# RMS statistics of the GLA output moved into the ScalarE evacuation of each chunk, with the mixed-phase schedule reordered around it

A Trainium2 kernel in raw Bass, reviewed for correctness before it was run.

## The reference

~~~python
import math
import jax, jax.numpy as jnp
from jax import lax
import numpy as np
D_MODEL = 1024
BATCH = 1
SEQ = 512
DEPTH = 1
DEC_BATCH = 1
DEC_SEQ = 64
PAST_LEN = 128
CHUNK = 64
D_MIX = D_MODEL
POOL_WIDTH = D_MIX // 2
POOL_WINDOWS = (2, 4, 8, 16)
POOL_GROUPS = len(POOL_WINDOWS)
POOL_GROUP = POOL_WIDTH // POOL_GROUPS
POOL_HIST = max(POOL_WINDOWS) - 1
GLA_HEADS = 4
GLA_DV = (D_MIX - POOL_WIDTH) // GLA_HEADS
GLA_DK = GLA_DV // 2
GATE_RANK = 16
GATE_NORMALIZER = 16.0
N_IN = POOL_WIDTH + 2 * GLA_HEADS * GLA_DK + 2 * GLA_HEADS * GLA_DV + GATE_RANK
SPLITS = (POOL_WIDTH,
          POOL_WIDTH + GLA_HEADS * GLA_DK,
          POOL_WIDTH + 2 * GLA_HEADS * GLA_DK,
          POOL_WIDTH + 2 * GLA_HEADS * GLA_DK + GLA_HEADS * GLA_DV,
          POOL_WIDTH + 2 * GLA_HEADS * GLA_DK + 2 * GLA_HEADS * GLA_DV)
NUM_EXPERTS = 32
TOP_K = 4
EXPERT_FF = D_MODEL
SWIGLU_LIMIT = 7.0
SWIGLU_ALPHA = 1.702
MOE_BLOCK = 128
LN_EPS = 1e-5
RMS_EPS = 1e-6
kernel_name = "hybrid_pool_gla_moe_stream_step"
def _layer_norm(x, g, b):
    x32 = x.astype(jnp.float32)
    mu = jnp.mean(x32, axis=-1, keepdims=True)
    var = jnp.mean(jnp.square(x32 - mu), axis=-1, keepdims=True)
    return ((x32 - mu) * lax.rsqrt(var + LN_EPS) * g + b).astype(x.dtype)
def _pool_mix(u, hist, pos0, w_pool, pool_scale):
    B, L, _ = u.shape
    ext = jnp.concatenate([hist.astype(u.dtype), u], axis=1)
    ext32 = ext.astype(jnp.float32)
    cs = jnp.concatenate([jnp.zeros((B, 1, POOL_WIDTH), jnp.float32),
                          jnp.cumsum(ext32, axis=1)], axis=1)
    pos = pos0 + jnp.arange(L)
    s0 = POOL_HIST + 1
    means = []
    for gi, w in enumerate(POOL_WINDOWS):
        sl = slice(gi * POOL_GROUP, (gi + 1) * POOL_GROUP)
        s = cs[:, s0:s0 + L, sl] - cs[:, s0 - w:s0 - w + L, sl]
        cnt = jnp.minimum(pos + 1, w).astype(jnp.float32)[None, :, None]
        means.append(s / cnt)
    pooled = jnp.concatenate(means, axis=-1) - u.astype(jnp.float32)
    z = jnp.einsum('blgc,gcd->blgd', pooled.reshape(B, L, POOL_GROUPS, POOL_GROUP),
                   w_pool.astype(jnp.float32)).reshape(B, L, POOL_WIDTH)
    out = (z * pool_scale.astype(jnp.float32)).astype(u.dtype)
    return out, ext[:, -POOL_HIST:].astype(hist.dtype)
def _gla(q, k, v, g, s0):
    B, L, H, dk = q.shape
    dv = v.shape[-1]
    C = CHUNK if L % CHUNK == 0 else L
    n = L // C
    def to_chunks(a):
        return a.astype(jnp.float32).reshape(B, n, C, H, a.shape[-1]).transpose(1, 0, 3, 2, 4)
    mask = jnp.tril(jnp.ones((C, C), dtype=bool))[:, :, None]
    def step(S, inp):
        qc, kc, vc, gc = inp
        b = jnp.cumsum(gc, axis=2)
        diff = b[:, :, :, None, :] - b[:, :, None, :, :]
        decay = jnp.where(mask, jnp.exp(jnp.minimum(diff, 0.0)), 0.0)
        att = jnp.einsum('bhid,bhjd,bhijd->bhij', qc, kc, decay)
        o = jnp.einsum('bhij,bhje->bhie', att, vc) + \
            jnp.einsum('bhid,bhde->bhie', qc * jnp.exp(b), S)
        bl = b[:, :, -1]
        S_new = jnp.exp(bl)[..., None] * S + \
            jnp.einsum('bhjd,bhje->bhde', kc * jnp.exp(bl[:, :, None, :] - b), vc)
        return S_new, o
    S_fin, o = lax.scan(step, s0.astype(jnp.float32),
                        (to_chunks(q), to_chunks(k), to_chunks(v), to_chunks(g)))
    o = o.transpose(1, 0, 3, 2, 4).reshape(B, L, H, dv)
    return o, S_fin.astype(s0.dtype)
def _moe(x2, w_router, b_router, w_gu, b_gu, w_down, b_down):
    N, D = x2.shape
    logits = jnp.dot(x2, w_router).astype(jnp.float32) + b_router.astype(jnp.float32)
    top_val, top_idx = lax.top_k(logits, TOP_K)
    gates = jax.nn.softmax(top_val, axis=-1)
    NK = N * TOP_K
    flat_e = top_idx.reshape(-1)
    flat_tok = jnp.repeat(jnp.arange(N, dtype=jnp.int32), TOP_K)
    order = jnp.argsort(flat_e)
    sorted_e = flat_e[order]
    sorted_tok = flat_tok[order]
    sorted_gate = gates.reshape(-1)[order]
    counts = jnp.bincount(flat_e, length=NUM_EXPERTS)
    padded = ((counts + MOE_BLOCK - 1) // MOE_BLOCK) * MOE_BLOCK
    pad_end = jnp.cumsum(padded)
    pad_start = pad_end - padded
    start = jnp.cumsum(counts) - counts
    dest = pad_start[sorted_e] + (jnp.arange(NK) - start[sorted_e])
    n_blocks = -(-NK // MOE_BLOCK) + NUM_EXPERTS
    m_pad = n_blocks * MOE_BLOCK
    row_tok = jnp.zeros((m_pad,), jnp.int32).at[dest].set(sorted_tok)
    block_start = jnp.arange(n_blocks) * MOE_BLOCK
    block_expert = jnp.minimum(jnp.searchsorted(pad_end, block_start, side='right'),
                               NUM_EXPERTS - 1)
    def block_fn(args):
        e, rows = args
        xb = x2[rows]
        gu = jnp.dot(xb, w_gu[e]) + b_gu[e]
        gate, up = gu[:, :EXPERT_FF], gu[:, EXPERT_FF:]
        gate = jnp.minimum(gate, SWIGLU_LIMIT)
        up = jnp.clip(up, -SWIGLU_LIMIT, SWIGLU_LIMIT)
        hmid = gate * jax.nn.sigmoid(SWIGLU_ALPHA * gate) * (up + 1.0)
        return jnp.dot(hmid, w_down[e]) + b_down[e]
    out_blocks = lax.map(block_fn, (block_expert, row_tok.reshape(n_blocks, MOE_BLOCK)))
    y_rows = out_blocks.reshape(m_pad, D)[dest]
    y = jax.ops.segment_sum(y_rows.astype(jnp.float32) * sorted_gate[:, None],
                            sorted_tok, num_segments=N)
    return y.astype(x2.dtype)
def _layer(x, hist, s0, pos0, w_in, w_pool, pool_scale, w_gate_up, b_gate, gla_norm_w,
           w_out, ln1_g, ln1_b, w_router, b_router, w_gu, b_gu, w_down, b_down, ln2_g, ln2_b):
    B, L, _ = x.shape
    alpha = (2.0 * DEPTH) ** 0.25
    proj = jnp.einsum('bld,de->ble', x, w_in)
    u, q, k, v, r, glr = jnp.split(proj, SPLITS, axis=-1)
    pool_out, new_hist = _pool_mix(u, hist, pos0, w_pool, pool_scale)
    qh = q.reshape(B, L, GLA_HEADS, GLA_DK) * (GLA_DK ** -0.5)
    kh = k.reshape(B, L, GLA_HEADS, GLA_DK)
    vh = v.reshape(B, L, GLA_HEADS, GLA_DV)
    gk = (jnp.einsum('blr,re->ble', glr, w_gate_up) + b_gate).astype(jnp.float32)
    g = (jax.nn.log_sigmoid(gk) / GATE_NORMALIZER).reshape(B, L, GLA_HEADS, GLA_DK)
    o, new_s = _gla(qh, kh, vh, g, s0)
    o = o * lax.rsqrt(jnp.mean(jnp.square(o), axis=-1, keepdims=True) + RMS_EPS) * gla_norm_w
    o = (o.reshape(B, L, GLA_HEADS * GLA_DV) * jax.nn.silu(r.astype(jnp.float32))).astype(x.dtype)
    mix = jnp.einsum('ble,ed->bld', jnp.concatenate([pool_out, o], axis=-1), w_out)
    h = _layer_norm(alpha * x + mix, ln1_g, ln1_b)
    moe_out = _moe(h.reshape(B * L, D_MODEL), w_router, b_router, w_gu, b_gu,
                   w_down, b_down).reshape(B, L, D_MODEL)
    y = _layer_norm(alpha * h + moe_out, ln2_g, ln2_b)
    return y, new_hist, new_s
def setup_inputs(seed: int = 0) -> dict:
    key = jax.random.key(seed)
    ks = jax.random.split(key, 24)
    beta = (8.0 * DEPTH) ** -0.25
    nrm = lambda kk, shape, s: jax.random.normal(kk, shape, jnp.float32) * s
    return {
        "x_prompt": nrm(ks[0], (BATCH, SEQ, D_MODEL), 1.0),
        "x_sample": nrm(ks[1], (DEC_BATCH, DEC_SEQ, D_MODEL), 1.0),
        "state_pool": nrm(ks[2], (DEPTH, DEC_BATCH, POOL_HIST, POOL_WIDTH), 1.0),
        "state_gla": nrm(ks[3], (DEPTH, DEC_BATCH, GLA_HEADS, GLA_DK, GLA_DV), 1.0),
        "w_in": nrm(ks[4], (DEPTH, D_MODEL, N_IN), D_MODEL ** -0.5),
        "w_pool": nrm(ks[5], (DEPTH, POOL_GROUPS, POOL_GROUP, POOL_GROUP), POOL_GROUP ** -0.5),
        "pool_scale": 1.0 + nrm(ks[6], (DEPTH, POOL_WIDTH), 0.02),
        "w_gate_up": nrm(ks[7], (DEPTH, GATE_RANK, GLA_HEADS * GLA_DK), GATE_RANK ** -0.5),
        "b_gate": nrm(ks[8], (DEPTH, GLA_HEADS * GLA_DK), 0.01),
        "gla_norm_w": 1.0 + nrm(ks[9], (DEPTH, GLA_DV), 0.02),
        "w_out": nrm(ks[10], (DEPTH, D_MIX, D_MODEL), beta * D_MIX ** -0.5),
        "ln1_g": 1.0 + nrm(ks[11], (DEPTH, D_MODEL), 0.02),
        "ln1_b": nrm(ks[12], (DEPTH, D_MODEL), 0.01),
        "w_router": nrm(ks[13], (DEPTH, D_MODEL, NUM_EXPERTS), D_MODEL ** -0.5),
        "b_router": nrm(ks[14], (DEPTH, NUM_EXPERTS), 0.01),
        "w_gu": nrm(ks[15], (DEPTH, NUM_EXPERTS, D_MODEL, 2 * EXPERT_FF), D_MODEL ** -0.5),
        "b_gu": nrm(ks[16], (DEPTH, NUM_EXPERTS, 2 * EXPERT_FF), 0.01),
        "w_down": nrm(ks[17], (DEPTH, NUM_EXPERTS, EXPERT_FF, D_MODEL), beta * EXPERT_FF ** -0.5),
        "b_down": nrm(ks[18], (DEPTH, NUM_EXPERTS, D_MODEL), 0.01),
        "ln2_g": 1.0 + nrm(ks[19], (DEPTH, D_MODEL), 0.02),
        "ln2_b": nrm(ks[20], (DEPTH, D_MODEL), 0.01),
    }
def reference(x_prompt, x_sample, state_pool, state_gla, w_in, w_pool, pool_scale, w_gate_up,
              b_gate, gla_norm_w, w_out, ln1_g, ln1_b, w_router, b_router, w_gu, b_gu,
              w_down, b_down, ln2_g, ln2_b):
    xp, xs = x_prompt, x_sample
    bp = x_prompt.shape[0]
    pool_p, gla_p, pool_s, gla_s = [], [], [], []
    for l in range(DEPTH):
        prm = (w_in[l], w_pool[l], pool_scale[l], w_gate_up[l], b_gate[l], gla_norm_w[l],
               w_out[l], ln1_g[l], ln1_b[l], w_router[l], b_router[l], w_gu[l], b_gu[l],
               w_down[l], b_down[l], ln2_g[l], ln2_b[l])
        hist0 = jnp.zeros((bp, POOL_HIST, POOL_WIDTH), state_pool.dtype)
        s0 = jnp.zeros((bp, GLA_HEADS, GLA_DK, GLA_DV), state_gla.dtype)
        xp, hp, sp = _layer(xp, hist0, s0, 0, *prm)
        xs, hs, ss = _layer(xs, state_pool[l], state_gla[l], PAST_LEN, *prm)
        pool_p.append(hp)
        gla_p.append(sp)
        pool_s.append(hs)
        gla_s.append(ss)
    y_prompt, y_sample = xp, xs
    new_state_pool_prompt = jnp.stack(pool_p)
    new_state_gla_prompt = jnp.stack(gla_p)
    new_state_pool_sample = jnp.stack(pool_s)
    new_state_gla_sample = jnp.stack(gla_s)
    return (y_prompt, y_sample, new_state_pool_prompt, new_state_gla_prompt,
            new_state_pool_sample, new_state_gla_sample)
_drawn_inputs = setup_inputs
def setup_inputs(seed=0):
    import zlib
    import numpy as np
    out = dict(_drawn_inputs(seed))
    spreads = {}
    factors = {'pool_scale': 2.768,
     'b_gate': 7.911,
     'b_router': 2.938,
     'b_gu': 8.0,
     'b_down': 8.0,
     'ln2_g': 2.834,
     'ln2_b': 5.898}
    for name, (base, spread) in spreads.items():
        noise = np.random.default_rng([zlib.crc32(name.encode()), seed]).standard_normal(out[name].shape)
        drawn = base * np.exp(spread * noise) if base else spread * noise
        out[name] = __import__('jax').numpy.asarray(drawn.astype(out[name].dtype))
    for name, factor in factors.items():
        out[name] = (out[name] * factor).astype(out[name].dtype)
    return out
~~~

## The kernel before

This version passed the check below.

Parts that the change does not touch are left out, as marked.

~~~python
import concourse.bass as bass
from concourse import mybir
from contextlib import ExitStack
F32 = mybir.dt.float32
I32 = mybir.dt.int32
U32 = mybir.dt.uint32
F16 = mybir.dt.float16
ALU = mybir.AluOpType
ACT = mybir.ActivationFunctionType
AX = mybir.AxisListType
P = 128
D = 1024
KT = D // P
PROMPT, SAMPLE = 512, 64
TOK = PROMPT + SAMPLE
TILES = 5
ROWS = [P, P, P, P, SAMPLE]
CHUNK = 64
NCH = TOK // CHUNK
HEADS, DK, DV = 4, 64, 128
HIST = 15
GROUPS = 4
RANK = 16
SEG_S = 16 + PROMPT
EXTW = SEG_S + 16 + SAMPLE
E = 32
TOPK = 4
FF = 1024
BLK = 96
MAXB = -(-TOK // BLK)
SLOT = 4096
RING = 8
PER = 6
UNROLL = 4
ALPHA = 2.0 ** 0.25
LN_EPS, RMS_EPS = 1e-5, 1e-6
GATE_NORM = 16.0
LIMIT, SWISH = 7.0, 1.702
W_UP, X_UP = 1024.0, 256.0
ROW_BUFS = 4
BUFS = 8
DOWN = 1.0 / (W_UP * X_UP)
CLAMP = 80.0 * GATE_NORM
def build(nc, x_prompt, x_sample, state_pool, state_gla, w_in, w_pool, pool_scale, w_gate_up,
# ... lines 45 to 47 left out
    with ExitStack() as ctx:
        def sem(name):
            return ctx.enter_context(nc.semaphore(name))
        ring = ctx.enter_context(nc.sbuf_tensor("ring", [P, RING * SLOT], F32))
        work = ctx.enter_context(nc.sbuf_tensor("work", [P, 20408], F32))
        bank = [ctx.enter_context(nc.psum_tensor(f"bank{i}", [P, 512], F32)) for i in range(4)]
        wide = [ctx.enter_context(nc.psum_tensor(f"wide{i}", [P, 1024], F32)) for i in range(2)]
        banks = bank + [wide[0][:, 0:512], wide[0][:, 512:1024], wide[1][:, 0:512],
                        wide[1][:, 512:1024]]
        h_dram = nc.dram_tensor("h_rows", (TOK, D), F32, kind="Internal").ap()
        acc_dram = nc.dram_tensor("acc_rows", (TOK + BLK, D), F32, kind="Internal").ap()
# ... lines 59 to 82 left out
        A = cursor[0]
# ... lines 84 to 88 left out
        G = take(2 * TOK).rearrange("p (m t) -> p m t", m=2)
        B = take(2 * TOK).rearrange("p (m t) -> p m t", m=2)
        X = take(2 * TOK).rearrange("p (m t) -> p m t", m=2)
# ... lines 92 to 96 left out
        wp_sb = take(GROUPS * P).rearrange("p (g d) -> p g d", g=GROUPS)
        causal = take(CHUNK)[0:CHUNK, :]
        rcnt = take(GROUPS * 16).rearrange("p (g t) -> p g t", g=GROUPS)
        S_in = take(HEADS * DV)[0:DK, :].rearrange("p (h e) -> p h e", h=HEADS)
        decay = take(HEADS * NCH)[0:DK, :].rearrange("p (h c) -> p h c", h=HEADS)
        stats = take(64)
        spare = take(512)
        sq_at = dec_at + TILES * 512
        state_rows = take(1024)[0:HIST, :].rearrange("p (s c) -> p s c", s=2)
        xn = ring[:, 6 * SLOT:6 * SLOT + TILES * D].rearrange("p (t d) -> p t d", t=TILES)
# ... lines 107 to 112 left out
        keep = ring[:, tail7 + 1344:tail7 + 1344 + TOK]
        S_samp = ring[0:DK, 6 * SLOT + 7680:8 * SLOT].rearrange("p (h e) -> p h e", h=HEADS)
        v64 = ring[0:CHUNK, 8192:8192 + NCH * 512].rearrange("p (c e) -> p c e", c=NCH)
        kbln = ring[0:CHUNK, 12800:15104].rearrange("p (c n) -> p c n", c=NCH)
        S_pp = [ring[0:DK, 15104 + 512 * i:15616 + 512 * i].rearrange("p (h e) -> p h e", h=HEADS)
                for i in range(2)]
        kd = ring[0:DK, 0:2304].rearrange("p (h t) -> p h t", h=HEADS)
        qd = ring[0:DK, 3584:5888].rearrange("p (c h t) -> p c h t", c=NCH, h=HEADS)
        qb = ring[0:DK, 5888:8192].rearrange("p (h t) -> p h t", h=HEADS)
        kblT = ring[:, 2304:3456].rearrange("p (m t) -> p m t", m=2)
        pool_a, pool_b = [ring[:, 3584 - (i + 1) * EXTW:3584 - i * EXTW] for i in range(2)]
# ... lines 124 to 194 left out
        att_ready, att_out = sem("att_ready"), sem("att_out")
        o_ready, o_out = sem("o_ready"), sem("o_out")
        su_ready, s_done = sem("su_ready"), sem("s_done")
        gates_done = sem("gates_done")
        ms_ready, rms_ready = sem("ms_ready"), sem("rms_ready")
        o_norm, oT_ready = sem("o_norm"), sem("oT_ready")
        oT_hi, oT_out = sem("oT_hi"), sem("oT_out")
# ... lines 202 to 214 left out
        hot_ready, table_ready, rows_known = sem("hot_ready"), sem("table_ready"), sem("rows_known")
        table_copied, pad_found = sem("table_copied"), sem("pad_found")
        gathered = [sem(f"gathered{i}") for i in range(2)]
        gT_ready, gT_hi, gT_out = sem("gT_ready"), sem("gT_hi"), sem("gT_out")
        hi_done, unit_used = sem("hi_done"), sem("unit_used")
        gate_free, gate_min = sem("gate_free"), sem("gate_min")
        up_free, up_clip, sig_done, gate_up = sem("up_free"), sem("up_clip"), sem("sig_done"), sem("gate_up")
        hm_done, out_ready = sem("hm_done"), sem("out_ready")
        scattered = sem("scattered")
        passed = sem("passed")
        ov_setup, ov_known, ov_pick = sem("ov_setup"), sem("ov_known"), sem("ov_pick")
        acc_out, ln2_in = sem("acc_out"), sem("ln2_in")
        y_done, y_stored = sem("y_done"), sem("y_stored")
        N_SMALL, N_LATER = 6, 4
        PIECES = [("qk", 512, 4, 2), ("v", 1024, 5, 3), ("u", 0, 0, 4), ("r", 1536, 1, 5)]
        KINDS = [piece[0] for piece in PIECES]
        def parts(p):
            at = PIECES[p][3] * SLOT
            return [ring[:, at + i * SLOT // 2:at + (i + 1) * SLOT // 2].bitcast(F16)
                    .rearrange("p (k n) -> p k n", k=KT) for i in range(2)]
        units = [("qk", m, a, n) for m in range(4) for a, n in ((0, 512), (512, 64))]
        units += [("glr", 0, 0, 512), ("glr", 0, 512, 64)]
        units += [("gk", m, a, n) for m in range(2) for a, n in ((0, 512), (512, 64))]
        units += [("v", t, t * P, ROWS[t]) for t in range(TILES)]
        units += [("u", m, a, n) for m in range(4) for a, n in ((0, 512), (512, 64))]
        units += [("r", t, t * P, ROWS[t]) for t in range(TILES)]
        END = {k: max(i for i, u in enumerate(units) if u[0] == k) + 1 for k in ("glr", "qk", "gk", "u", "v", "r")}
        CH_ORDER = [0, 8, 1, 2, 3, 4, 5, 6, 7]
        U, R = END["v"], END["u"]
        MIXED = [("kbl", f) for f in range(5)] + [("unit", U), ("unit", U + 1), ("score", 0), ("score", 1)]
        MIXED += [("unit", U + 2), ("unit", U + 3), ("score", 2), ("score", 3), ("score", 4)]
        MIXED += [("unit", U + 4), ("unit", U + 5), ("chunk", 0), ("chunk", 1), ("unit", U + 6), ("unit", U + 7)]
        MIXED += [("chunk", 2), ("unit", R), ("hist", 0)]
        for t in range(3):
            MIXED += [("chunk", 3 + t), ("gate", t), ("unit", R + 1 + t)]
        MIXED += [("chunk", 6), ("gate", 3), ("w_out", 0), ("w_out", 1), ("unit", R + 4), ("chunk", 7), ("gate", 4)]
        MIXED += [("z", i) for i in range(4)] + [("chunk", 8), ("w_out", 2)]
        MIXED += [("z", i) for i in range(4, 8)] + [("w_out", 3), ("norm", 0), ("norm", 1)]
        MIXED += [("w_out", 4), ("w_out", 5), ("norm", 2), ("oT", 0), ("norm", 3), ("oT", 1)]
        MIXED += [("w_out", 6), ("w_out", 7), ("norm", 4), ("oT", 2), ("oT", 3), ("oT", 4)]
        def unit_bank(i):
            return banks[2 + i % 6] if i < END["v"] else banks[6 + i % 2]
        def z_bank(i):
            return banks[2 + i % 2]
        def hold(eng, s, value):
            eng.wait_ge(s, value)
            eng.sem_inc(passed, 1)
        def in_order(eng, s):
            n = [0]
            def step(ins):
                ins.then_inc(s, 1)
                n[0] += 1
                eng.wait_ge(s, n[0])
            return step
        block = ctx.enter_context(nc.Block())
        TURNS = E // UNROLL
        EARLIER = [1, 1, 0, 0, 2, 2, 0, 0]
        def piece_slot(j, i):
            return (j * PER + i + 2) % RING
        def landed(it, j, i):
            return it * 48 + 16 * (EARLIER[piece_slot(j, i)] + (j * PER + i) // RING + 1)
        def landed_again(b, i):
            return b * 16 + 16 * (EARLIER[i] + 1 + 3 * TURNS)
        def unit_done(n, u):
            return n * 16 + (u + 1 + BUFS)
        def down_done(n):
            return n * 2 + 6
        def experts(eng, body):
            with eng.Fori(0, TURNS - 1) as it:
                for j in range(UNROLL):
                    body(it, it * UNROLL + j, j, UNROLL)
            for j in range(UNROLL):
                body(TURNS - 1, (TURNS - 1) * UNROLL + j, j, UNROLL - 1 - j)
        @block.sync
        def _(sp):
# ... lines 290 to 310 left out
            for s in range(2):
                sp.wait_ge(proj_ready, END["ur"[s]])
                sp.dma_start(slot(4 + s, 4, 1024), w_out[0, 512 * s:512 * s + 512, :]
                             .rearrange("(k p) n -> p k n", p=P)).then_inc(slot_in[4 + s], 16)
            sp.wait_ge(gates_done, 1)
# ... lines 316 to 360 left out
        def _(pool):
            step = in_order(pool, pool_order)
            step(pool.memset(ident, 0.0))
            pool.affine_select(out=ident, in_=ident, compare_op=ALU.not_equal, fill=1.0, base=0,
                               pattern=[[-1, P]], channel_multiplier=1).then_inc(made, 1)
            step(pool.memset(ones, 1.0))
            pool.affine_select(out=tri, in_=ones, compare_op=ALU.is_ge, fill=0.0, base=-1,
                               pattern=[[1, P]], channel_multiplier=-1).then_inc(made, 1)
            pool.affine_select(out=causal, in_=ones[0:CHUNK, 0:CHUNK], compare_op=ALU.is_ge, fill=0.0,
                               base=0, pattern=[[1, CHUNK]], channel_multiplier=-1).then_inc(made, 1)
            pool.iota(iota1, pattern=[[1, P]], base=1, channel_multiplier=0,
                      allow_small_or_imprecise_dtypes=True).then_inc(made, 1)
            pool.iota(iota_e, pattern=[[1, E]], base=0, channel_multiplier=0,
                      allow_small_or_imprecise_dtypes=True).then_inc(made, 1)
            step(pool.memset(keep, 1.0))
            pool.memset(keep.rearrange("p (c t) -> p c t", t=CHUNK)[:, :, 0:1], 0.0).then_inc(made, 1)
            pool.memset(rank, 0.0).then_inc(made, 1)
            step(pool.memset(info, 0.0))
            step(pool.memset(info[:, :, :, 1], 1.0))
            for t in range(TILES):
                pool.iota(info[:, t, :, 2], pattern=[[0, E + 1]], base=t * P, channel_multiplier=1,
                          allow_small_or_imprecise_dtypes=True).then_inc(made, 1)
            pool.wait_ge(made, 4)
# ... lines 384 to 386 left out
            step(pool.memset(small[:, 64:80], -0.5))
            step(pool.iota(pad_row, pattern=[[0, 1]], base=TOK, channel_multiplier=1,
                           allow_small_or_imprecise_dtypes=True))
            pool.memset(ext[:, :, 0:16], 0.0).then_inc(made, 1)
# ... lines 391 to 397 left out
            for g in range(GROUPS):
                u = ext[:, g, :]
                src, dst, other = u, pool_a, pool_b
                for k in range(g + 1):
                    d = 1 << k
                    lo = 2 * d - 1
                    step(pool.tensor_tensor(dst[:, lo:], src[:, lo:], src[:, lo - d:EXTW - d], ALU.add))
                    src, dst, other = dst, other, dst
                step(pool.tensor_scalar(dst[:, 16:], src[:, 16:], 1.0 / (2 << g), None, ALU.mult))
# ... lines 407 to 409 left out
            for t in range(TILES):
                n = ROWS[t]
                pool.wait_ge(ms_ready, t + 1)
                pool.tensor_tensor(stats[0:n, 4 * t:4 * t + 4], stats[0:n, 4 * t:4 * t + 4],
                                   small[0:n, 64:68], ALU.pow).then_inc(rms_ready, 1)
            for t in range(TILES):
# ... lines 416 to 429 left out
            pool.wait_ge(layer_end, 4)
            pool.iota(val_e, pattern=[[1, E], [0, MAXB - 1]], base=0, channel_multiplier=0,
                      allow_small_or_imprecise_dtypes=True).then_inc(made, 1)
            pool.iota(val_b, pattern=[[0, E], [BLK, MAXB - 1]], base=BLK, channel_multiplier=0,
                      allow_small_or_imprecise_dtypes=True).then_inc(made, 1)
            def gather(m, q, q2):
# ... lines 436 to 441 left out
            def scatter(n, p):
                pool.wait_ge(out_ready, n + 2)
                hold(pool, scattered, n * 16 + 32)
                pool.indirect_dma_start(acc_dram, bass.IndirectOffsetOnAxis(ap=dst_i[p], axis=0),
                                        orow, None, bounds_check=TOK + BLK - 1,
                                        compute_op=ALU.add).then_inc(scattered, 16)
            def block_io(it, n, j, left):
                if left > 1:
# ... lines 450 to 469 left out
        def _(act):
            def evac_unit(i):
# ... lines 472 to 474 left out
                if kind == "glr":
                    ins = act.activation(glrT[:, a:a + n], pb[0:RANK, 0:n], ACT.Copy, scale=DOWN)
                elif kind == "qk":
                    ins = act.activation(qk[:, m, a:a + n], pb[:, 0:n], ACT.Copy, scale=DOWN)
                elif kind == "gk":
                    act.wait_ge(xT_out, 11)
                    ins = act.activation(G[:, m, a:a + n], pb[:, 0:n], ACT.Identity, bias=auxT[:, m:m + 1])
                elif kind == "u":
                    act.wait_ge(made, 7 + TILES + GROUPS + 2)
                    c = 16 + a if a < PROMPT else SEG_S + 16
# ... lines 485 to 537 left out
            evac(END["gk"] + 2)
            act.wait_ge(qd_done, 1)
            act.activation(G, B, ACT.Exp, scale=1.0 / GATE_NORM).then_inc(b_exp, 1)
            act.wait_ge(last_diff, 1)
            act.activation(X, X, ACT.Exp, scale=-1.0 / GATE_NORM).then_inc(last_exp, 1)
            for i in range(END["gk"] + 3, END["v"]):
                evac(i)
            def evac_kbl(f):
                act.wait_ge(kbl_T, f + 1)
                act.wait_ge(proj_ready, END["v"])
                c0, nc_ = 2 * f, min(2, NCH - 2 * f)
                act.activation(kbln[:, c0:c0 + nc_, :], banks[f % 2][0:CHUNK, 0:256 * nc_]
                               .rearrange("p (c n) -> p c n", n=256), ACT.Copy).then_inc(kbl_out, 1)
            def evac_z(i):
                g, (a, n) = i // 2, ((0, 512), (512, 64))[i % 2]
                act.wait_ge(z_ready, i + 1)
                act.activation(zh[:, g, a:a + n], z_bank(i)[:, 0:n], ACT.Copy,
                               scale=auxT[:, 2 + g:3 + g]).then_inc(z_hi, 1)
            def w_out_hi(k):
                act.wait_ge(slot_in[4 + k // 4], 32)
                if k < 4:
                    act.wait_ge(att_ready, 5)
                    act.wait_ge(kbl_T, 5)
                    if k >= 2:
                        act.wait_ge(pooled, GROUPS)
                else:
                    act.wait_ge(o_ready, NCH)
                act.activation(wo_hi[k], slot(4 + k // 4, 4, 1024)[:, k % 4, :], ACT.Copy, scale=W_UP)\
                   .then_inc(wout_hi, 1)
            def evac_o(i):
                c = CH_ORDER[i]
                act.wait_ge(o_ready, i + 1)
                base = CHUNK * (c % 2)
                act.activation(o_nat[base:base + CHUNK, c // 2, :], banks[4 + i % 2][0:CHUNK, :], ACT.Copy)\
                   .then_inc(o_out, 1)
            def evac_oT(t):
                n = ROWS[t]
                act.wait_ge(oT_ready, t + 1)
                act.activation(oh[:, :, t * P:t * P + n], banks[t % 2][:, 0:4 * P]
                               .rearrange("p (m t) -> p m t", m=4)[:, :, 0:n], ACT.Copy,
                               scale=auxT[:, 6:7]).then_inc(oT_hi, 1)
            for what, i in MIXED:
                if what == "kbl":
                    evac_kbl(i)
                elif what == "unit":
                    evac(i)
                elif what == "chunk":
                    evac_o(i)
                elif what == "z":
                    evac_z(i)
                elif what == "w_out":
                    w_out_hi(i)
                    if i == 3:
                        act.wait_ge(state_rows_out, 1)
                        act.dma_start(pool_prompt[0, 0], state_rows[:, 0, :]).then_inc(states_out, 16)
                        act.dma_start(pool_sample[0, 0], state_rows[:, 1, :]).then_inc(states_out, 16)
                        act.wait_ge(s_done, NCH)
                        act.dma_start(gla_prompt[0, 0].rearrange("h d e -> d h e"), S_pp[0])\
                           .then_inc(states_out, 16)
                        act.dma_start(gla_sample[0, 0].rearrange("h d e -> d h e"), S_samp)\
                           .then_inc(states_out, 16)
                elif what == "oT":
                    evac_oT(i)
            def evac_hT(t):
                n = ROWS[t]
                if t >= 2:
                    act.wait_ge(logit_ready, t - 1)
# ... lines 605 to 608 left out
            for t in range(TILES):
# ... lines 610 to 616 left out
                act.activation(small[0:n, 16:20], small[0:n, 0:4], ACT.Exp, bias=small[0:n, 8:9],
                               accum_out=small[0:n, 20:21]).then_inc(top_exp, 1)
            act.wait_ge(mix_ready, TILES)
            act.dma_start(bd_sb, b_down[0]).then_inc(bd_in, 16)
# ... lines 621 to 676 left out
        def _(pe):
# ... lines 678 to 692 left out
            def unit_out(i):
                kind, m, a, n = units[i]
                if i >= END["v"]:
                    pe.wait_ge(proj_out, i - 1)
                elif i >= 6:
                    pe.wait_ge(proj_out, i - 5)
                pb = unit_bank(i)
                if kind in ("qk", "u"):
                    pe.wait_ge(win_lo, 4 * KINDS.index(kind) + m + 1)
                elif kind in ("v", "r"):
                    pe.wait_ge(win_lo, 4 * KINDS.index(kind) + 4)
                elif kind == "glr":
                    pe.wait_ge(glr_lo, 1)
                if kind == "gk":
# ... lines 707 to 733 left out
            def kbl_tokens(f):
                if f >= 2:
                    pe.wait_ge(kbl_out, f - 1)
                for c in range(2 * f, min(2 * f + 2, NCH)):
                    for m in range(2):
                        last = pe.transpose(banks[f % 2][0:CHUNK, (c % 2) * 256 + m * P:(c % 2) * 256 + (m + 1) * P],
                                            kblT[:, m, c * CHUNK:(c + 1) * CHUNK], ident)
                last.then_inc(kbl_T, 1)
# ... lines 742 to 768 left out
            def chunk(i):
# ... lines 770 to 782 left out
                if i >= 2:
                    pe.wait_ge(o_out, i - 1)
                S = S_in if c == 8 else S_pp[c % 2]
                for h in range(HEADS):
# ... lines 787 to 813 left out
            for what, i in MIXED:
# ... lines 815 to 826 left out
                elif what == "oT":
                    if i == 0:
                        pe.wait_ge(z_out, 8)
                        pe.wait_ge(o_out, NCH)
                        pe.wait_ge(proj_out, END["r"])
                        pe.wait_ge(s_done, NCH)
# ... lines 833 to 912 left out
            up_bank = [bank[3], wide[0][:, 512:1024]]
            def unit(n, u, q):
                half, which = u // 8, (u // 4) % 2
                out, free = ((gate_bank, gate_free), (up_bank, up_free))[which]
# ... lines 917 to 943 left out
            def pe_block(it, n, j, left):
                for u in range(8):
                    unit(n, u, j % 2)
                if left > 1:
                    table(n + 2, n + 2)
                for u in range(8, 16):
                    unit(n, u, j % 2)
                if left > 0:
                    rows(n + 1, (j + 1) % 2, it * 32 + 16 * ((j + 1) // 2 + 1), n + (3 if left > 1 else 2))
# ... lines 953 to 966 left out
            with pe.If(more > 0):
                with pe.Fori(0, more) as b:
# ... lines 969 to 972 left out
                    for u in range(16):
                        unit(b + E, u, 0)
                    down(b + E, [4, 5], [landed_again(b, 4), landed_again(b, 5)])
        @block.vector
        def _(dve):
# ... lines 978 to 1011 left out
            for m in range(2):
                step(dve.tensor_tensor_scan(B[:, m, :], keep, G[:, m, :], 0.0, ALU.mult, ALU.add))
            B3 = B.rearrange("p m (c t) -> p (m c) t", t=CHUNK)
            X3 = X.rearrange("p m (c t) -> p (m c) t", t=CHUNK)
            G4 = G.rearrange("p m (c t) -> p m c t", t=CHUNK)
            mid = B3[:, :, CHUNK // 2 - 1:CHUNK // 2].to_broadcast([P, 2 * NCH, CHUNK])
            end = B3[:, :, CHUNK - 1:CHUNK].to_broadcast([P, 2 * NCH, CHUNK])
            step(dve.tensor_tensor(X3, B3, mid, ALU.subtract))
            dve.tensor_scalar(X, X, CLAMP, -CLAMP, ALU.min, ALU.max).then_inc(mid_diff, 1)
# ... lines 1021 to 1024 left out
            qd_m = qd.rearrange("p c h t -> p h c t")
            q4 = qk[:, 0:2, :].rearrange("p m (c t) -> p m c t", t=CHUNK)
            for half in range(2):
                hp = slice(64 * half, 64 * half + 64)
# ... lines 1029 to 1036 left out
            for half in range(2):
                hp = slice(64 * half, 64 * half + 64)
                step(dve.scalar_tensor_tensor(qb[:, half::2, :], qk[hp, 0:2, :], DK ** -0.5, G[hp, :, :],
                                              ALU.mult, ALU.mult))
                step(dve.tensor_copy(decay[:, half::2, :], G4[hp, :, :, CHUNK - 1]))
            dve.wait_ge(proj_ready, END["v"])
            step(dve.memset(S_pp[0], 0.0))
            dve.nop().then_inc(decayed, 1)
            def mask(f):
                c0, k = 2 * f, min(2, NCH - 2 * f)
                dve.wait_ge(att_ready, f + 1)
                dst = attT[:, c0:c0 + k, :, :].rearrange("p c h i -> p (c h) i")
                src = banks[2 + f % 2][0:CHUNK, 0:256 * k].rearrange("p (a i) -> p a i", i=CHUNK)
                step(dve.tensor_scalar(dst, src, 3e38, -3e38, ALU.min, ALU.max))
                dve.tensor_tensor(dst, dst, causal.unsqueeze(1).to_broadcast([CHUNK, 4 * k, CHUNK]),
                                  ALU.mult).then_inc(att_out, 1)
            def history():
                dve.wait_ge(state_T, 1)
                for st in range(2):
                    step(dve.tensor_copy(state_rows[:, st, :], banks[2 + st][0:HIST, :]))
                dve.nop().then_inc(state_rows_out, 1)
            def silu(t):
                n = ROWS[t]
                dve.wait_ge(proj_out, END["u"] + t + 1)
                step(dve.tensor_tensor(r[0:n, t, :], r[0:n, t, :], sig[0:n, t, :], ALU.mult))
                if t == TILES - 1:
                    dve.nop().then_inc(gates_done, 1)
            def state(i, c):
                S_old, S_new = (S_in, S_samp) if c == 8 else (S_pp[c % 2], S_pp[(c + 1) % 2])
                dve.wait_ge(su_ready, i + 1)
                if i >= 1:
                    dve.wait_ge(o_ready, i)
                for h in range(HEADS):
                    last = dve.scalar_tensor_tensor(S_new[:, h, :], S_old[:, h, :], decay[:, h, c:c + 1],
                                                    banks[i % 2][0:DK, h * DV:(h + 1) * DV], ALU.mult, ALU.add)
                last.then_inc(s_done, 1)
                dve.wait_ge(s_done, i + 1)
            def norm(t):
                n = ROWS[t]
                dve.wait_ge(o_out, {0: 3, 1: 5, 2: 7, 3: 9, 4: 9}[t])
                o = o_nat[0:n, t, :]
                o3 = o.rearrange("p (h e) -> p h e", h=HEADS)
                sq = work[0:n, sq_at:sq_at + 512]
                step(dve.tensor_tensor(sq, o, o, ALU.mult))
                step(dve.tensor_reduce(stats[0:n, 32:36], sq.rearrange("p (h e) -> p h e", h=HEADS), AX.X, ALU.add))
                dve.tensor_scalar(stats[0:n, 4 * t:4 * t + 4], stats[0:n, 32:36], 1.0 / DV, RMS_EPS,
                                  ALU.mult, ALU.add).then_inc(ms_ready, 1)
                step(dve.tensor_tensor(o, o, r[0:n, t, :], ALU.mult))
                dve.wait_ge(rms_ready, t + 1)
                dve.tensor_tensor(o3, o3, stats[0:n, 4 * t:4 * t + 4].unsqueeze(2).to_broadcast([n, HEADS, DV]),
                                  ALU.mult).then_inc(o_norm, 1)
            def z_lo(i):
                g, (a, n) = i // 2, ((0, 512), (512, 64))[i % 2]
                dve.wait_ge(z_hi, i + 1)
                dve.scalar_tensor_tensor(zl[:, g, a:a + n], z_bank(i)[:, 0:n], auxT[:, 2 + g:3 + g],
                                         zh[:, g, a:a + n], ALU.mult, ALU.subtract).then_inc(z_out, 1)
            def w_out_lo(k):
                dve.wait_ge(wout_hi, k + 1)
                dve.scalar_tensor_tensor(wo_lo[k], slot(4 + k // 4, 4, 1024)[:, k % 4, :], W_UP, wo_hi[k],
                                         ALU.mult, ALU.subtract).then_inc(wout_lo, 1)
            def oT_lo(t):
                n = ROWS[t]
                dve.wait_ge(oT_hi, t + 1)
                dve.scalar_tensor_tensor(ol[:, :, t * P:t * P + n], banks[t % 2][:, 0:4 * P]
                                         .rearrange("p (m t) -> p m t", m=4)[:, :, 0:n], auxT[:, 6:7],
                                         oh[:, :, t * P:t * P + n], ALU.mult, ALU.subtract).then_inc(oT_out, 1)
            for what, i in MIXED:
                if what == "score":
                    mask(i)
                elif what == "oT":
                    oT_lo(i)
                elif what == "z":
                    z_lo(i)
                elif what == "w_out":
                    w_out_lo(i)
                elif what == "chunk":
                    state(i, CH_ORDER[i])
                elif what == "hist":
                    history()
                elif what == "gate":
                    silu(i)
                elif what == "norm":
                    norm(i)
            def moments(v, n, t, eps):
                mean = small[0:n, 40 + 2 * (t % 2):42 + 2 * (t % 2)]
                for c in range(2):
                    step(dve.bn_stats(small[0:n, 24 + 6 * c:30 + 6 * c], v[:, 512 * c:512 * c + 512]))
                step(dve.bn_aggr(mean, small[0:n, 24:36]))
                dve.tensor_scalar(small[0:n, 48 + t:49 + t], mean[:, 1:2], eps, None, ALU.add)\
                   .then_inc(var_ready, 1)
            def normalize(v, n, t, g, b, turn):
                step(dve.scalar_tensor_tensor(v, v, small[0:n, 40 + 2 * (t % 2):41 + 2 * (t % 2)], g[0:n, :],
                                              ALU.subtract, ALU.mult))
                dve.wait_ge(std_ready, turn + t + 1)
                return dve.scalar_tensor_tensor(v, v, small[0:n, 48 + t:49 + t], b[0:n, :], ALU.mult, ALU.add)
            def route(t):
                n = ROWS[t]
                logit, top, idx = small[0:n, 0:8], small[0:n, 0:8], small[0:n, 80:88].bitcast(U32)
                lg = stats[0:n, 0:E]
                fi, g4 = small[0:n, 12:16], small[0:n, 16:20]
                dve.wait_ge(logit_ready, t + 1)
                step(dve.tensor_tensor(lg, banks[2][0:n, 0:E], br_sb[0:n, :], ALU.add))
                step(dve.max(top, lg))
                step(dve.tensor_scalar(small[0:n, 8:9], top[:, 0:1], -1.0, None, ALU.mult))
                dve.nop().then_inc(top_done, 1)
                step(dve.max_index(idx, top, lg))
                step(dve.tensor_copy(fi, idx[:, 0:4]))
                mem, gate = member[0:n, t, :], info[0:n, t, 0:E, 0]
                hot_k, gate_k = [work[0:n, sq_at + i * TOPK * E:sq_at + (i + 1) * TOPK * E]
                                 .rearrange("p (k e) -> p k e", e=E) for i in range(2)]
                step(dve.tensor_tensor(hot_k, iota_e[0:n, :].unsqueeze(1).to_broadcast([n, TOPK, E]),
                                       fi.unsqueeze(2).to_broadcast([n, TOPK, E]), ALU.is_equal))
                step(dve.tensor_reduce(mem, hot_k.rearrange("p k e -> p e k"), AX.X, ALU.add))
                dve.wait_ge(top_exp, t + 1)
                step(dve.reciprocal(small[0:n, 21:22], small[0:n, 20:21]))
                step(dve.tensor_scalar(g4, g4, small[0:n, 21:22], 1.0 / ALPHA, ALU.mult, ALU.mult))
                step(dve.tensor_tensor(gate_k, hot_k, g4.unsqueeze(2).to_broadcast([n, TOPK, E]), ALU.mult))
                step(dve.tensor_reduce(gate, gate_k.rearrange("p k e -> p e k"), AX.X, ALU.add))
                dve.nop().then_inc(routed, 1)
            def rank_tile(t):
                n = ROWS[t]
                dve.wait_ge(pos_ready, t + 1)
                step(dve.scalar_tensor_tensor(rank[0:n, t, 0:E], banks[3][0:n, 0:E], 1.0, member[0:n, t, :],
                                              ALU.add, ALU.mult))
                dve.nop().then_inc(ranked, 1)
            dve.wait_ge(ln_in, 32)
            for t in range(TILES):
                n = ROWS[t]
                dve.wait_ge(mix_ready, t + 1)
                v = xn[0:n, t, :]
                dve.scalar_tensor_tensor(v, v, ALPHA / DOWN, wide[t % 2][0:n, :], ALU.mult, ALU.add)\
                   .then_inc(mix_used, 1)
                dve.wait_ge(mix_used, t + 1)
# ... lines 1170 to 1186 left out
            def counts():
                dve.wait_ge(cnt_ready, 1)
                step(dve.tensor_copy(count, banks[3][:, 256:256 + E]))
                for j in range(MAXB - 1):
                    step(dve.tensor_scalar(over[:, :, j], count, float(BLK * (j + 1)), None, ALU.is_gt))
                step(dve.tensor_reduce(n_over[:, 0:1], over.rearrange("p e j -> p (e j)"), AX.X, ALU.add))
                dve.tensor_copy(n_over_i[:, 0:1], n_over[:, 0:1]).then_inc(cnt_done, 1)
                dve.wait_ge(cnt_done, 1)
            def onehot(m, e, first=None):
                if not isinstance(m, int) or m > 0:
                    dve.wait_ge(table_ready, m)
                for t in range(TILES):
# ... lines 1199 to 1202 left out
                    else:
                        last = dve.tensor_scalar(hot[0:n, t, :], iota1[0:n, 0:BLK], first[0:n, :], place,
                                                 ALU.add, ALU.is_equal)
                last.then_inc(hot_ready, 1)
            def rows_of(m, q, last):
# ... lines 1208 to 1215 left out
                dve.wait_ge(pad_found, m + 1)
                dve.scalar_tensor_tensor(dst_i[q], slots[q][:, 2:3], pad_f, slots[q][:, 2:3], ALU.add, ALU.max)\
                   .then_inc(rows_known, 1)
            def act_half(n, half, e):
# ... lines 1220 to 1225 left out
                def tile(b):
                    return b[:, 0:4 * BLK].rearrange("p (c s) -> p c s", c=4)
                dve.scalar_tensor_tensor(g1, tile(gb), DOWN, bias(4 * half), ALU.mult, ALU.add)\
                   .then_inc(gate_free, 1)
                dve.wait_ge(gate_free, n * 2 + (half + 3))
                dve.tensor_scalar(g1, g1, LIMIT, None, ALU.min).then_inc(gate_min, 1)
                dve.wait_ge(unit_used, unit_done(n, 8 * half + 7))
                dve.scalar_tensor_tensor(u1, tile(ub), DOWN, bias(8 + 4 * half), ALU.mult, ALU.add)\
                   .then_inc(up_free, 1)
                dve.wait_ge(up_free, n * 2 + (half + 3))
# ... lines 1236 to 1238 left out
                dve.wait_ge(sig_done, n * 2 + (half + 1))
                dve.scalar_tensor_tensor(u1, u1, 1.0, g1, ALU.add, ALU.mult).then_inc(gate_up, 1)
                dve.wait_ge(gate_up, n * 2 + (half + 1))
                dve.wait_ge(down_read, n * 2 + 4)
# ... lines 1243 to 1282 left out
            with dve.If(more > 0):
# ... lines 1284 to 1286 left out
                dve.wait_ge(ov_setup, 1)
                dve.tensor_tensor_scan(before, val_one, flat, 0.0, ALU.mult, ALU.add).then_inc(ov_setup, 1)
                dve.wait_ge(ov_setup, 2)
                dve.tensor_tensor(before, before, flat, ALU.mult).then_inc(ov_setup, 1)
                dve.wait_ge(ov_setup, 3)
                with dve.Fori(0, more) as b:
                    dve.wait_ge(down_read, down_done(b + (E - 1)))
                    number = iota1[:, bass.ds(b, 1)]
                    for i, val in enumerate((val_e, val_b)):
                        dve.scalar_tensor_tensor(val_one, before, number, val, ALU.is_equal, ALU.mult,
                                                 accum_out=cur[:, i:i + 1]).then_inc(ov_pick, 1)
                        dve.wait_ge(ov_pick, b * 2 + (i + 1))
                    dve.tensor_copy(cur_i, cur).then_inc(ov_known, 1)
# ... lines 1300 to 1318 left out
_INS = ["x_prompt", "x_sample", "state_pool", "state_gla", "w_in", "w_pool", "pool_scale",
        "w_gate_up", "b_gate", "gla_norm_w", "w_out", "ln1_g", "ln1_b", "w_router", "b_router",
        "w_gu", "b_gu", "w_down", "b_down", "ln2_g", "ln2_b"]
_OUTS = [(1, 512, 1024), (1, 64, 1024), (1, 1, 15, 512), (1, 1, 4, 64, 128), (1, 1, 15, 512),
         (1, 1, 4, 64, 128)]
def kernel(**inputs):
# ... lines 1325 to 1329 left out
    for name in _INS:
        a = np.ascontiguousarray(inputs[name])
        arrays[f"in_{name}"] = a
        args.append(nc.dram_tensor(f"in_{name}", a.shape, mybir.dt.from_np(a.dtype), kind="ExternalInput").ap())
    for i, shape in enumerate(_OUTS):
        args.append(nc.dram_tensor(f"out_{i}", shape, F32, kind="ExternalOutput").ap())
# ... lines 1336 to 1339 left out
~~~

## The change

The sum of squares behind the per-head RMS norm is taken while ScalarE evacuates each chunk from PSUM, using Square activations with an accumulator output. This removes a full-width multiply and a reduction per tile from VectorE. A short `mean` step then scales the sums and adds epsilon, so that GpSimd can compute the power early. The shared `MIXED` list is rearranged so that the means, norms and output-weight splits fill gaps between chunks.

~~~diff
--- before.py
+++ after.py
@@ -244,15 +244,15 @@
         MIXED = [("kbl", f) for f in range(5)] + [("unit", U), ("unit", U + 1), ("score", 0), ("score", 1)]
         MIXED += [("unit", U + 2), ("unit", U + 3), ("score", 2), ("score", 3), ("score", 4)]
         MIXED += [("unit", U + 4), ("unit", U + 5), ("chunk", 0), ("chunk", 1), ("unit", U + 6), ("unit", U + 7)]
         MIXED += [("chunk", 2), ("unit", R), ("hist", 0)]
-        for t in range(3):
-            MIXED += [("chunk", 3 + t), ("gate", t), ("unit", R + 1 + t)]
-        MIXED += [("chunk", 6), ("gate", 3), ("w_out", 0), ("w_out", 1), ("unit", R + 4), ("chunk", 7), ("gate", 4)]
-        MIXED += [("z", i) for i in range(4)] + [("chunk", 8), ("w_out", 2)]
-        MIXED += [("z", i) for i in range(4, 8)] + [("w_out", 3), ("norm", 0), ("norm", 1)]
-        MIXED += [("w_out", 4), ("w_out", 5), ("norm", 2), ("oT", 0), ("norm", 3), ("oT", 1)]
-        MIXED += [("w_out", 6), ("w_out", 7), ("norm", 4), ("oT", 2), ("oT", 3), ("oT", 4)]
+        MIXED += [("chunk", 3), ("gate", 0), ("unit", R + 1), ("chunk", 4), ("gate", 1), ("mean", 0), ("w_out", 0)]
+        MIXED += [("unit", R + 2), ("chunk", 5), ("gate", 2), ("w_out", 1), ("unit", R + 3), ("chunk", 6)]
+        MIXED += [("gate", 3), ("mean", 1), ("unit", R + 4), ("chunk", 7), ("gate", 4), ("norm", 0)]
+        MIXED += [("z", i) for i in range(4)] + [("chunk", 8), ("mean", 2), ("mean", 3), ("mean", 4), ("w_out", 2)]
+        MIXED += [("z", i) for i in range(4, 8)] + [("w_out", 3), ("norm", 1)]
+        MIXED += [("oT", 0), ("norm", 2), ("w_out", 4), ("w_out", 5), ("w_out", 6), ("w_out", 7)]
+        MIXED += [("norm", 3), ("oT", 1), ("norm", 4), ("oT", 2), ("oT", 3), ("oT", 4)]
         def unit_bank(i):
             return banks[2 + i % 6] if i < END["v"] else banks[6 + i % 2]
         def z_bank(i):
             return banks[2 + i % 2]
@@ -567,8 +567,11 @@
             def evac_o(i):
                 c = CH_ORDER[i]
                 act.wait_ge(o_ready, i + 1)
                 base = CHUNK * (c % 2)
+                for h in range(HEADS):
+                    act.activation(work[base:base + CHUNK, sq_at:sq_at + DV], banks[4 + i % 2][0:CHUNK, h * DV:(h + 1) * DV],
+                                   ACT.Square, accum_out=stats[base:base + CHUNK, 4 * (c // 2) + h:4 * (c // 2) + h + 1])
                 act.activation(o_nat[base:base + CHUNK, c // 2, :], banks[4 + i % 2][0:CHUNK, :], ACT.Copy)\
                    .then_inc(o_out, 1)
             def evac_oT(t):
                 n = ROWS[t]
@@ -1070,18 +1073,17 @@
                     last = dve.scalar_tensor_tensor(S_new[:, h, :], S_old[:, h, :], decay[:, h, c:c + 1],
                                                     banks[i % 2][0:DK, h * DV:(h + 1) * DV], ALU.mult, ALU.add)
                 last.then_inc(s_done, 1)
                 dve.wait_ge(s_done, i + 1)
+            def mean_square(t):
+                n = ROWS[t]
+                dve.wait_ge(o_out, {0: 3, 1: 5, 2: 7, 3: 9, 4: 9}[t])
+                dve.tensor_scalar(stats[0:n, 4 * t:4 * t + 4], stats[0:n, 4 * t:4 * t + 4], 1.0 / DV, RMS_EPS,
+                                  ALU.mult, ALU.add).then_inc(ms_ready, 1)
             def norm(t):
                 n = ROWS[t]
-                dve.wait_ge(o_out, {0: 3, 1: 5, 2: 7, 3: 9, 4: 9}[t])
                 o = o_nat[0:n, t, :]
                 o3 = o.rearrange("p (h e) -> p h e", h=HEADS)
-                sq = work[0:n, sq_at:sq_at + 512]
-                step(dve.tensor_tensor(sq, o, o, ALU.mult))
-                step(dve.tensor_reduce(stats[0:n, 32:36], sq.rearrange("p (h e) -> p h e", h=HEADS), AX.X, ALU.add))
-                dve.tensor_scalar(stats[0:n, 4 * t:4 * t + 4], stats[0:n, 32:36], 1.0 / DV, RMS_EPS,
-                                  ALU.mult, ALU.add).then_inc(ms_ready, 1)
                 step(dve.tensor_tensor(o, o, r[0:n, t, :], ALU.mult))
                 dve.wait_ge(rms_ready, t + 1)
                 dve.tensor_tensor(o3, o3, stats[0:n, 4 * t:4 * t + 4].unsqueeze(2).to_broadcast([n, HEADS, DV]),
                                   ALU.mult).then_inc(o_norm, 1)
@@ -1114,8 +1116,10 @@
                 elif what == "hist":
                     history()
                 elif what == "gate":
                     silu(i)
+                elif what == "mean":
+                    mean_square(i)
                 elif what == "norm":
                     norm(i)
             def moments(v, n, t, eps):
                 mean = small[0:n, 40 + 2 * (t % 2):42 + 2 * (t % 2)]
~~~

## The check

The check is the build for the chip, then a run in the instruction-level simulator with its race detector on. The run must end, and the outputs must be finite and agree with the reference within bounds. The ways it can end:

A. it passes
B. a data race: two accesses to the same memory (SBUF, PSUM or DRAM) that nothing orders, a PSUM bank conflict among them
C. a semaphore race: a wait that different increments can meet, or an increment or clear that is not ordered with a wait and can change what the wait sees
D. deadlock or hang: instructions wait on each other for ever, whether the build finds the cycle, the simulator stops, or the run times out
E. NaN or inf turns up in an output or on the way
F. wrong values: finite, but they differ from the reference by more than the check allows
G. a read of memory that was never written or still holds another tile's data, or an access out of bounds
H. the build refuses the kernel: no space, an operand or instruction that the hardware rules do not allow, or a check of the builder such as low-precision accumulation
I. the chip stops the program with an error

## The review, before the run

**Scratch at `sq_at` (least trusted place).** Four Squares per chunk write the same `work[base:base + CHUNK, sq_at:sq_at + DV]`, and no semaphore separates them. Chunks 0 and 8 (`CH_ORDER` steps 0 and 1) also share `base` 0. These are write-after-write pairs on one engine, and nobody reads the scratch. ScalarE is a strict FIFO queue (the Trainium skill, "PSUM — Partial Sum Buffer"). The hazard measured in "VectorE: DVE Perf Modes" is a read after a write, which does not occur here. The remaining risk is a detector that demands a semaphore even for same-engine overwrites. Elsewhere the author waits between such writes, for example `step(pool.memset(keep, 1.0))`, but steps nearly everything.

**What else lives at `sq_at`.** The old scratch was first written after `("gate", 4)`; the new one is written from chunk 0. The definition of `dec_at` is hidden. `dec_at + TILES * 512` fits a `[P, TILES, 512]` overlay on G, B and X, which would put the scratch at X[256:384]. X is last used to build `kblT`, before the `kbl` transposes, and ScalarE has waited on `kbl_T` by then. The next user, `hot_k` in `route`, runs on VectorE after `o_out` reached 9.

**`stats`.** ScalarE writes column `4 * (c // 2) + h` on partitions `base..base+63`. Chunks 2t and 2t+1 fill both halves of columns 4t..4t+3. Chunk 8 fills columns 16..19 on partitions 0..63, and tile 4 reads only `n = 64` rows. No unwritten byte is read. The existing Exp already uses `accum_out` without clearing it, so the output overwrites.

**ScalarE to VectorE order.** Only the trailing Copy increments `o_out`, and the Squares precede it in the queue. The old kernel already relied on in-order completion, with `last.then_inc(s_done, 1)` covering four head writes. `mean_square` waits {3, 5, 7, 9, 9}. With order 0, 8, 1, 2, … these values cover chunks (0,1), (2,3), (4,5), (6,7) and 8.

`norm` lost its own `o_out` wait, but `mean` for the same tile runs earlier on the same queue.

**VectorE, GpSimd, VectorE.** Means appear as 0, 1, 2, 3, 4, matching `pool.wait_ge(ms_ready, t + 1)`. GpSimd updates the columns in place, and `norm` waits `rms_ready`. ScalarE's writes for later tiles use other columns.

**PSUM.** The Squares read banks 4 and 5, as the Copy does. The tensor engine reuses a bank only after `pe.wait_ge(o_out, i - 1)`, which the Copy raises last. Units of this phase use banks 6 and 7, and state updates use 0 and 1.

**Deadlock.** The tensor engine handles none of the moved kinds, so its order is unchanged. `w_out` 0 now follows `unit R+1` and chunk 4 on ScalarE. It needs `slot_in[4]` at 32, which needs `proj_ready` at `END["u"]`, already passed. `norm 0` before `z 0` needs the GpSimd power, which follows pooling and does not need z. `oT 0` needs `z_out` 8 and `o_norm` 1, both issued earlier by VectorE. `w_out` 4..7 after `oT 0` need `o_ready` 9 and the second weight load, both already reachable. `norm 3` precedes `oT 1`, and `norm 4` precedes `oT 2`.

Gate t needs `unit R+t` evacuated; in every case that unit stands before the matching chunk on ScalarE.

**Early `w_out` 0 and 1.** The destinations are guarded by `att_ready` 5 and `kbl_T` 5, and by `pooled` for k ≥ 2. These are explicit waits, independent of list position. VectorE's low half waits `wout_hi`.

**Operands and numerics.** Input on partitions 0..63 with output on 64..127 is what the old Copy already did, and `accum_out` starts on the same partition as the output. All data are fp32. The squares use the unscaled PSUM value, the same value that `o_nat` held before gating, and the 1/128 and epsilon step is unchanged.

Chances: A 0.64, B 0.23, C 0.01, D 0.04, E 0.01, F 0.03, G 0.01, H 0.02, I 0.01.

Forecast: A.

## The result

The version failed with a data race.

~~~text
RaceCondition: Single-core race (core 0)
WRITE(work) without proper synchronization with prior op WRITE(work) which is Activation instruction #68, but this WRITE is only synchronized with Activation instructions through #65.
Prior Instruction I-904 : ACT Activation wait:S[o_ready]>=1 out=[dt.float32@work_set+13848:[[20408, 64], [1, 128]], dt.float32@work_set+18756:[[20408, 64], [1, 1]]] in=[dt.float32@wide0_set:[[1024, 64], [1, 128]], 0, 1, 0] func=ActivationFunctionType.Square 
Current Instruction I-905 : ACT Activation out=[dt.float32@work_set+13848:[[20408, 64], [1, 128]], dt.float32@work_set+18757:[[20408, 64], [1, 1]]] in=[dt.float32@wide0_set+128:[[1024, 64], [1, 128]], 0, 1, 0] func=ActivationFunctionType.Square 
~~~

## The repair

A later version passed the same check. Against the failing version:

~~~diff
--- before.py
+++ after.py
@@ -562,20 +562,22 @@
                         act.wait_ge(pooled, GROUPS)
                 else:
                     act.wait_ge(o_ready, NCH)
                 act.activation(wo_hi[k], slot(4 + k // 4, 4, 1024)[:, k % 4, :], ACT.Copy, scale=W_UP)\
                    .then_inc(wout_hi, 1)
             def evac_o(i):
                 c = CH_ORDER[i]
                 act.wait_ge(o_ready, i + 1)
                 base = CHUNK * (c % 2)
+                if i >= 1:
+                    act.wait_ge(o_out, i)
                 for h in range(HEADS):
-                    act.activation(work[base:base + CHUNK, sq_at:sq_at + DV], banks[4 + i % 2][0:CHUNK, h * DV:(h + 1) * DV],
+                    act.activation(work[base:base + CHUNK, sq_at + h * DV:sq_at + (h + 1) * DV], banks[4 + i % 2][0:CHUNK, h * DV:(h + 1) * DV],
                                    ACT.Square, accum_out=stats[base:base + CHUNK, 4 * (c // 2) + h:4 * (c // 2) + h + 1])
                 act.activation(o_nat[base:base + CHUNK, c // 2, :], banks[4 + i % 2][0:CHUNK, :], ACT.Copy)\
                    .then_inc(o_out, 1)
             def evac_oT(t):
                 n = ROWS[t]
                 act.wait_ge(oT_ready, t + 1)
                 act.activation(oh[:, :, t * P:t * P + n], banks[t % 2][:, 0:4 * P]
                                .rearrange("p (m t) -> p m t", m=4)[:, :, 0:n], ACT.Copy,
                                scale=auxT[:, 6:7]).then_inc(oT_hi, 1)
~~~

## Why

The fault is in the loop added to `evac_o`. All four heads write their Square result to the same scratch, `work[base:base + CHUNK, sq_at:sq_at + DV]`. No activation in the loop raises a semaphore, and ScalarE does not wait between them. Only the closing Copy has `.then_inc(o_out, 1)`.

The message can be placed exactly. I-904 waits on `o_ready` >= 1, and `act.wait_ge(o_ready, i + 1)` gives that value at `i = 0`. There `c = CH_ORDER[0] = 0`, `base = 0`, and the source bank is `banks[4]`, the first half of `wide[0]`. Its input has no column offset, so it is head 0.

I-905 reads `wide0_set+128`, which is head 1 of the same chunk. Both write 64 partitions by 128 columns at `work_set+13848`, so `sq_at` is 13848. The accumulator outputs lie at 18756 and 18757. They are different columns, so only the scratch overlaps. I-905 is ordered after Activation instructions only through #65, and the earlier write is #68. The detector did not take ScalarE's issue order as synchronization for these two overlapping writes.

Heads 2 and 3 repeat the pattern. A second pair crosses chunks. Steps 0 and 1 are chunks 0 and 8, both with `base` 0, and they stand next to each other in `MIXED`. The run stopped at the first pair, so the later ones are not run.

The repair has two parts:

- `sq_at + h * DV:sq_at + (h + 1) * DV` gives each head its own 128 columns, 13848 to 14359 in all. This removes the reported overlap, because the four Squares of a chunk no longer share bytes.
- `if i >= 1: act.wait_ge(o_out, i)` makes a chunk wait for the previous chunk's Copy. That Copy follows the previous Squares in the queue, so the wait orders them too. In the shown code it is what orders step 1 after step 0, whose scratch and partitions coincide. It cannot deadlock, because the Copy of step `i - 1` stands earlier in the same queue.

For later steps the need for the wait is less clear. From step 1 on the bases run 0, 64, 0, 64, …, so the last user of the same partitions is two steps back. The tensor engine already waits `pe.wait_ge(o_out, i - 1)` for `i >= 2` inside `chunk`. If its `o_ready` increment comes after that wait, those pairs are already ordered. The increment is among the lines left out, so a wait at `i == 1` alone might suffice (not run).

These lines cure the overlap as the checker defines it: one part removes shared bytes and the other adds real order. They should not change any computed value: no shown code reads the squares, and `hot_k` and `gate_k` later overwrite the first 256 of the 512 columns before reading them.

The repair does not touch the new `MIXED` order, `mean_square`, the shortened `norm` or the column layout of `stats`, and they passed with it. They have nothing to do with this failure. The wait alone would leave the reported pair as it was, since it is not issued at `i = 0`. The separate columns alone were not run; steps 0 and 1 would then still share bytes.

## On a chip

Probably only the checker objects. The PSUM page gives ScalarE a strict FIFO queue, no shown code reads the squared scratch, and the accumulator outputs that matter go to separate columns or partitions. No run on a chip is shown, and the stale-data hazard that the VectorE page measures is a read after a write, which does not occur on this scratch.

## The review in hindsight

The review named the cause and the place, then chose the other letter. It called the scratch the least trusted place, saw that four Squares "write the same" range with "no semaphore", and even found the chunk 0 and chunk 8 pair. It gave B 0.23.

The statement "ScalarE is a strict FIFO queue" is right, but it argues about the chip, while the check is a race detector. The review did name the remaining risk, a detector that "demands a semaphore even for same-engine overwrites". What went wrong is that it gave this risk too little weight.

The code held a near twin. In the overflow loop, VectorE writes the same `val_one` twice with `accum_out=cur[:, i:i + 1]`, and each write is followed by `dve.wait_ge(ov_pick, b * 2 + (i + 1))`. The two accumulator columns differ, and the wait after the second write covers the final copy. The wait after the first therefore most likely serves the overwrite of `val_one`. The pair of memsets on `keep`, which the review quoted itself, is also a plain overwrite on one engine with a wait between. The review set the `keep` pair aside with "but steps nearly everything" and did not mention `val_one`.

Its checks of counts, banks, `stats` columns and deadlock agree with the repaired version, which kept all of those and passed.

## What to carry to other kernels

When a loop uses an instruction only for its accumulator output, treat the unused main output as a real write. Give each trip its own columns, or, between trips that share them, wait on a semaphore that the earlier trip raises. Judge same-engine overwrites by the rule of the check: this race detector refused two overlapping writes that only the engine's queue order separated, though no shown code reads the data. Then look at the next call of the same code for the same overlap, as with two adjacent chunks on equal partitions.
